# A change to a kernel

A Trainium2 kernel in Tile for eight cores. Each change is traced through the code before it is run; then its result is given, and at the end why.

## The inputs

From the reference program:

~~~python
D_MODEL = 1024
BATCH = 1
SEQ = 1024
DEPTH = 2
GRID_W = 64
CTX_LEN = 256
N_MIXERS = 2
D_RNN = 1024
RG_HEADS = 8
RG_BLOCK = D_RNN // RG_HEADS
RG_CONV = 4
RG_C = 8.0
POOL_WINDOWS = (2, 4, 8, 16)
N_POOL_GROUPS = len(POOL_WINDOWS)
POOL_GROUP = D_MODEL // N_POOL_GROUPS
D_FF = 3 * D_MODEL
FFN_CONV = 3
N_MOD = 6
N_RG_LAYERS = (DEPTH + 1) // 2
N_POOL_LAYERS = DEPTH // 2
EPS = 1e-6
kernel_name = "hybrid_rglru_pool_dit_trunk"
_drawn_inputs = setup_float32
def setup_float32(seed: int = 0) -> dict:
    key = jax.random.key(0)
    ks = iter(jax.random.split(key, 32))
    f32 = jnp.float32
    def nrm(shape, scale):
        return jax.random.normal(next(ks), shape, f32) * scale
    a0 = jax.random.uniform(next(ks), (N_RG_LAYERS, 2, D_RNN), f32, 0.9, 0.999)
    return {
        "x": nrm((BATCH, SEQ, D_MODEL), 1.0),
        "c": nrm((BATCH, D_MODEL), 1.0),
        "ctx": nrm((BATCH, CTX_LEN, D_MODEL), 1.0),
        "c_ctx": nrm((D_MODEL,), 1.0),
        "ada_w": nrm((DEPTH, D_MODEL, N_MOD * D_MODEL), 0.5 * D_MODEL ** -0.5),
        "ada_b": nrm((DEPTH, N_MOD * D_MODEL), 0.01),
        "norm_pre_mix": 1.0 + nrm((DEPTH, D_MODEL), 0.05),
        "norm_post_mix": 1.0 + nrm((DEPTH, D_MODEL), 0.05),
        "norm_pre_ffn": 1.0 + nrm((DEPTH, D_MODEL), 0.05),
        "norm_post_ffn": 1.0 + nrm((DEPTH, D_MODEL), 0.05),
        "rg_w_in": nrm((N_RG_LAYERS, D_MODEL, 2 * D_RNN), D_MODEL ** -0.5),
        "rg_conv_w": nrm((N_RG_LAYERS, RG_CONV, D_RNN), RG_CONV ** -0.5),
        "rg_conv_b": nrm((N_RG_LAYERS, D_RNN), 0.01),
        "rg_gate_a_w": nrm((N_RG_LAYERS, 2, RG_HEADS, RG_BLOCK, RG_BLOCK), RG_BLOCK ** -0.5),
        "rg_gate_a_b": nrm((N_RG_LAYERS, 2, D_RNN), 0.01),
        "rg_gate_x_w": nrm((N_RG_LAYERS, 2, RG_HEADS, RG_BLOCK, RG_BLOCK), RG_BLOCK ** -0.5),
        "rg_gate_x_b": nrm((N_RG_LAYERS, 2, D_RNN), 0.01),
        "rg_lambda": jnp.log(a0) - jnp.log1p(-a0),
        "rg_w_out": nrm((N_RG_LAYERS, D_RNN, D_MODEL), D_RNN ** -0.5),
        "pool_w": nrm((N_POOL_LAYERS, N_POOL_GROUPS, POOL_GROUP, POOL_GROUP), POOL_GROUP ** -0.5),
        "pool_b": nrm((N_POOL_LAYERS, D_MODEL), 0.01),
        "pool_scale": 1.0 + nrm((N_POOL_LAYERS, D_MODEL), 0.1),
        "ffn_w_up": nrm((DEPTH, D_MODEL, 2 * D_FF), D_MODEL ** -0.5),
        "ffn_conv_w": nrm((DEPTH, FFN_CONV, D_FF), FFN_CONV ** -0.5),
        "ffn_conv_b": nrm((DEPTH, D_FF), 0.01),
        "ffn_w_down": nrm((DEPTH, D_FF, D_MODEL), D_FF ** -0.5),
    }
def setup_float32(seed=0):
    import zlib
    import numpy as np
    out = dict(_drawn_inputs(seed))
    spreads = {}
    factors = {'ctx': 4.244,
     'norm_post_mix': 2.679,
     'norm_post_ffn': 2.917,
     'rg_conv_b': 6.093,
     'rg_gate_a_b': 39.289,
     'rg_gate_x_b': 23.543,
     'pool_b': 8.0,
     'ffn_conv_b': 8.0}
    for name, (base, spread) in spreads.items():
        noise = np.random.default_rng([zlib.crc32(name.encode()), seed]).standard_normal(out[name].shape)
        drawn = base * np.exp(spread * noise) if base else spread * noise
        out[name] = __import__('jax').numpy.asarray(drawn.astype(out[name].dtype))
    for name, factor in factors.items():
        out[name] = (out[name] * factor).astype(out[name].dtype)
    return out
def setup_inputs():
    return {k: jnp.asarray(v).astype(jnp.bfloat16) for k, v in setup_float32(0).items()}
~~~

## The kernel

This version passes the check below. Parts that the changes do not touch are left out, as marked.

~~~python
import numpy as np
import concourse.bass as bass
import concourse.tile as tile
from concourse import mybir
from concourse.libnrt import PhysicalAddress, get_dma_mask_from_physical, logical_to_physical_core_id
F32 = mybir.dt.float32
BF = mybir.dt.bfloat16
A = mybir.ActivationFunctionType
OP = mybir.AluOpType
ET = mybir.EngineType
GROUPS = [list(range(8))]
EPS = 1e-6
# ... lines 13 to 18 stand in the diff
        "ctx": (None, S8, None),
        "rg_conv_w": (None, None, S8),
        "rg_conv_b": (None, S8),
        "rg_gate_a_w": (None, None, S8, None, None),
        "rg_gate_x_w": (None, None, S8, None, None),
        "rg_gate_a_b": (None, None, S8),
        "rg_gate_x_b": (None, None, S8),
        "rg_lambda": (None, None, S8),
# ... lines 27 to 29 left out
def pool_tables():
    q = np.zeros((4, 16, 64, 16, 64), np.float32)
    ic = np.zeros((4, 1024), np.float32)
    for g, w in enumerate((2, 4, 8, 16)):
        def band(n):
            t = np.arange(n)
            lo, hi = np.clip(t - w // 2, 0, n), np.clip(t + w // 2, 0, n)
            s = np.arange(n)[:, None]
            return ((s >= lo[None]) & (s < hi[None])).astype(np.float32), (hi - lo).astype(np.float32)
        br, cr = band(16)
        bc, cc = band(64)
# ... lines 41 to 46 left out
def kernel(tc, ins, outs):
# ... lines 48 to 50 left out
    ins = {k: t[tuple(slice(None) for _ in t.shape)] for k, t in ins.items()}
# ... lines 52 to 57 left out
    pid = nc.sync.partition_id()
# ... lines 59 to 61 left out
def body(tc, nc, ins, out, tabs, pid, P):
    v, act, pe, gp, sp = nc.vector, nc.scalar, nc.tensor, nc.gpsimd, nc.sync
    def after(d, on):
        tc.add_manual_dep(
            d.ins, on.ins.name,
            mybir.DependencyInfo(mybir.DependencyClass.Sync, mybir.DependencyReason.DATA),
            reason="order")
        return d
    def pt(shape, dt, name, **kw):
        return P.tile(shape, dt, name=name, **kw)
    class Exchange:
        def __init__(self, outs_):
            self.outs = outs_
            self.cm = tc.collective(replica_groups=GROUPS, shared_outs=outs_, sems=len(outs_))
        def __enter__(self):
            self.cc = self.cm.__enter__()
            return self
        def __exit__(self, *a):
            return self.cm.__exit__(*a)
        def send(self, i, mine, **kw):
            n = self.cc.remote_dma_broadcast_einops(self.outs[i], mine, remote_sem=self.cc.sems[i], **kw)
            self.cc.wait_inc(self.cc.sems[i], n, acquire=[self.outs[i]])
    GATHER = dict(repeat="R p f -> S p R f")
    A2A = dict(rearrange="R p (S f) -> S p R f")
    ident = pt([128, 128], BF, "ident")
    ones_f = pt([128, 128], F32, "ones_f")
    ones_s = pt([128, 128], BF, "ones_s")
    mhalf = pt([128, 1], F32, "mhalf")
# ... lines 90 to 96 stand in the diff
    ada0v = ins["ada_w"][0].rearrange("(k p) n -> p k n", p=128)
    ada1v = ins["ada_w"][1].rearrange("(k p) n -> p k n", p=128)
    wiv = ins["rg_w_in"][0].rearrange("(k p) n -> p k n", p=128)
    arenaA = pt([128, 8192], BF, "arenaA", tag="wd0")
    adaA = arenaA[:, 0:2048].rearrange("p (k n) -> p k n", k=8)
    adaB = arenaA[:, 2048:6144].rearrange("p (k n) -> p k n", k=8)
    ada1 = pt([128, 8192], BF, "arenaB", tag="wd1")[:, 0:6144].rearrange("p (k n) -> p k n", k=8)
# ... lines 104 to 107 left out
        return t.rearrange("p (k n) -> p k n", k=shape[1]) if len(shape) == 3 else t
    winr = carve(0, [128, 8, 128])
    wing = carve(1024, [128, 8, 128])
    wlr = carve(2048, [128, 8, 128])
    wlg = carve(3072, [128, 8, 128])
    wc = carve(4096, [128, 8, 128])
    gw = pt([128, 4, 128], BF, "gw")
# ... lines 115 to 132 stand in the diff
    v.memset(mhalf[:], -0.5)
    v.memset(epsc[:], EPS)
    v.memset(ones_f[:], 1.0)
    v.memset(ones_s[:], 1.0)
# ... lines 137 to 143 stand in the diff
    sq = pt([128, 512], BF, "sq")
    sqb = pt([128, 512], BF, "sqb")
    xhat = pt([128, 1024], BF, "xhat")
    xT = [pt([128, 8, b - a], BF, f"xT{c}") for c, (a, b) in enumerate(CUT)]
    xall = [pt([128, 8, 8, b - a], BF, f"xall{c}") for c, (a, b) in enumerate(CUT)]
    resT = pt([128, 8, 128], BF, "resT")
    x1T = pt([128, 8, 128], BF, "x1T")
    x1 = pt([128, 1024], BF, "x1")
    x2 = None
    wup = [pt([128, 8, 1024], BF, "wup0", tag="wup0")[:, :, 0:768], pt([128, 8, 768], BF, "wup1")]
    w_out = pt([128, 8, 1024], BF, "w_out", tag="big16")
# ... lines 155 to 157 left out
    def small(name, n=1, p=128):
        return pt([p, n], F32, name)
    def by_core(t, c):
        return t.rearrange("p (r t) -> p r t", r=8)[:, :, CUT[c][0]:CUT[c][1]]
    def cols(ps, c):
        return ps[:, 0:8 * (CUT[c][1] - CUT[c][0])]
    def cols_r(ps, c):
        return cols(ps, c).rearrange("p (r i) -> p r i", r=8)
# ... lines 166 to 172 stand in the diff
        m = small(name + "_m", p=n)
        v.tensor_scalar(m[:], parts[0], parts[1], EPS, OP.add, OP.add)
        r = small(name + "_r", p=n)
        gp.tensor_tensor(r[:], m[:], mhalf[0:n, :], OP.pow)
        return r
    def prefetch(func):
        act.activation(junk[:], epsc[:], func)
    def warm(n, ps, on=None):
        for i in range(n):
            m = pe.matmul(ps[:, 0:512], lhsT=ones_s[:], rhs=wz[:], start=True, stop=True)
            if i == 0 and on is not None:
                after(m, on)
    def make_row(name, gate, gain, eng):
        gc = small(name + "_c", 8)
        eng.tensor_tensor(gc[:], gate, gain, OP.mult)
        d = pt([128, 8, 128], F32, name + "_d", tag="rowdiag")
        eng.tensor_tensor(d[:], ident[:].unsqueeze(1).to_broadcast([128, 8, 128]),
                        gc[:].unsqueeze(2).to_broadcast([128, 8, 128]), OP.mult)
        row = pt([128, 1024], F32, name)
        ps = {}
        def spread(h, ps_of):
            ps[h] = ps_of(f"{name}_p{h}")
            pe.matmul(ps[h][:], lhsT=ones_f[:], rhs=d[:, 4 * h:4 * h + 4, :], start=True, stop=True)
        def finish(h):
            act.copy(row[:, 512 * h:512 * h + 512], ps[h][:])
# ... lines 198 to 234 left out
    with tc.sbuf_pool(name="rg", bufs=1) as B, tc.psum_pool(name="smps", bufs=2) as SM:
        def bt(shape, dt, name, **kw):
            return B.tile(shape, dt, name=name, **kw)
        def sm(shape, dt, name):
            return SM.tile(shape, dt, name=name, tag="sm")
# ... lines 240 to 242 left out
        ex = Exchange([gA[:]] + [flat(xall[c]) for c in range(3)] + [flat(call)])
# ... lines 244 to 247 left out
        s0 = [small(f"x0s{h}") for h in range(2)]
        act.activation(sq[:], x_in[:, 0:512], A.Square, scale=1.0 / 32.0, accum_out=s0[0][:])
        sqd = bt([128, 512], BF, "sqd")
        v.scalar_tensor_tensor(sqd[:], x_in[:, 512:1024], 1.0 / 1024.0, x_in[:, 512:1024], OP.mult, OP.mult,
                               accum_out=s0[1][:])
# ... lines 253 to 261 left out
        v.tensor_scalar(xhat[:, 0:512], x_in[:, 0:512], rx[:], None, OP.mult)
        act.activation(xhat[:, 512:1024], x_in[:, 512:1024], A.Copy, scale=rx[:])
        xp = sm([128, 8, 128], BF, "xp")
        for fb in range(8):
            pe.transpose(xp[:, fb, :], xhat[:, 128 * fb:128 * fb + 128], ident[:])
        v.tensor_copy(xT[2][:], xp[:, :, slice(*CUT[2])])
        mps = sm([128, 2, 2], F32, "mpsA")
# ... lines 269 to 272 left out
        mA = bt([128, 4], F32, "mA")
        v.tensor_copy(mA[:], mps[:].rearrange("p i s -> p (i s)"))
        act.copy(xT[1][:], xp[:, :, slice(*CUT[1])])
        v.tensor_copy(xT[0][:], xp[:, :, slice(*CUT[0])])
        ex.send(0, mA[:], **GATHER)
        for c in (2, 1, 0):
            ex.send(1 + c, xT[c][:].rearrange("p k i -> p (k i)"), **GATHER)
        sc0 = [small(f"c0s{h}", p=32) for h in range(2)]
        for h in range(2):
# ... lines 282 to 295 stand in the diff
                        adab(0, 0, 16).unsqueeze(2).to_broadcast([128, 16, 2]), OP.add)
        acol = bt([128, 2, 8], F32, "acol")
        shb = bt([128, 2, 8], BF, "shb")
        v.scalar_tensor_tensor(acol[:, 0], mod0[:, 8:16, 0], 1.0, parA[:, 0:8], OP.add, OP.mult)
        for k in range(8):
            v.tensor_scalar(wlr[:, k, :], winr[:, k, :], acol[:, 0, k:k + 1], None, OP.mult)
        for s in range(2):
            v.tensor_copy(shb[:, s], mod0[:, 0:8, s])
        chat = bt([32, 1024], BF, "chat")
        v.tensor_scalar(chat[:], ctx_in[:], rcx[:], None, OP.mult)
        v.scalar_tensor_tensor(acol[:, 1], mod0[:, 8:16, 1], 1.0, parA[:, 0:8], OP.add, OP.mult)
        cps = sm([128, 8, 32], BF, "cps")
        cT = bt([128, 8, 32], BF, "cT")
# ... lines 309 to 311 left out
        pb = sm([128, 4], F32, "pb")
        zb = bt([128, 4], F32, "zb")
        def z_mm(c):
            for k in range(8):
                z = pe.matmul(cols(rec[c], c), lhsT=wlr[:, k, :], rhs=xall[c][:, :, k, :],
                              start=(k == 0), stop=(k == 7))
            return z
        def z_out(c):
            act.activation(by_core(rlv, c), cols_r(rec[c], c), A.Identity, bias=zb[:, 0:1])
        z_mm(2)
        for s in range(2):
            for k in range(8):
# ... lines 324 to 348 stand in the diff
                after(sp.dma_start(out=gw[:, 2 * d + j, :], in_=ins[key][0, d, 0]), z)
        z_out(1)
        z_mm(0)
        z_out(0)
        for k in range(8):
            z = pe.matmul(rec[3], lhsT=wc[:, k, :], rhs=call[:, :, k, :], start=(k == 0), stop=(k == 7))
        v.tensor_scalar(rc[:, 2:258], rec[3], zb[:, 1:2], None, OP.add)
        after(sp.dma_start(out=adaB, in_=ada0v[:, :, bass.ds(pid * 512 + 2048, 512)]), z)
        after(sp.dma_start(out=wing, in_=wiv[:, :, bass.ds(pid * 128, 128)]), z)
        for o, n, src in (
                (0, 16, ins["norm_post_mix"].rearrange("l (a b) -> (l a) b", b=128)),
                (16, 16, ins["norm_pre_ffn"].rearrange("l (a b) -> (l a) b", b=128)),
                (32, 16, ins["norm_post_ffn"].rearrange("l (a b) -> (l a) b", b=128)),
                (48, 18, ins["ffn_conv_w"].rearrange("l k (m b) -> (l k m) b", b=128)),
                (66, 6, ins["ffn_conv_b"].rearrange("l (m b) -> (l m) b", b=128))):
            after(sp.dma_start(out=rb_[o:o + n, :], in_=src), z)
# ... lines 365 to 371 stand in the diff
                          start=(k == 0), stop=(k == 3))
        act.activation(ub[:, 256:768], cv[0], A.Identity, bias=cb)
        for k in range(4):
            pe.matmul(cv[2], lhsT=dg[:, k, :], rhs=rc[:, k:k + 256], start=(k == 0), stop=(k == 3))
        v.tensor_scalar(ub[:, 768:1280], cv[1], cb, None, OP.add)
        act.activation(ub[:, 0:256], cv[2], A.Identity, bias=cb)
        v.tensor_copy(ub[:, 1280:1536], ub[:, 0:256])
        zpool.__exit__(None, None, None)
        gpool = tc.psum_pool(name="rgps", bufs=2, reuse_waits="tile")
        PS = gpool.__enter__()
        def gate_mm(d, which):
            ps = PS.tile([128, 1536], F32, name=f"gt{d}{which}", tag="big")
            base = 0 if d == 0 else 256
            cuts = (0, 512, 1024, 1280)
            for a, b in zip(cuts, cuts[1:]):
                pe.matmul(ps[:, a:b], lhsT=gw[:, 2 * d + which, :], rhs=ub[:, base + a:base + b],
                          start=True, stop=True)
            return ps
        def gate_act(ps, d, which):
            th = bt([128, 1280], BF if which else F32, f"th{d}{which}", tag=f"thi{d}" if which else "thr")
            act.activation(th[:], ps[:, 0:1280], A.Tanh, scale=0.5, bias=hb[:, 2 * which + d:2 * which + d + 1])
# ... lines 393 to 423 left out
        t0 = tanh_t(0, thr0)
# ... lines 425 to 427 left out
        t1 = tanh_t(1, thr1)
        v0 = v_of(0, q0, t0)
        q1 = q_of(1, a1, v)
        w1 = w_of(1, thi1)
        v1 = v_of(1, q1, t1)
        for k in range(8):
            pe.matmul(pb[:, 2:3], lhsT=wing[:, k, :], rhs=shb[:, 0, k:k + 1], start=(k == 0), stop=(k == 7))
        mB = bt([128, 4], F32, "mB")
        mpsB = sm([128, 4], F32, "mpsB")
        for i in range(4):
            for k in range(8):
                zB = pe.matmul(mpsB[:, i:i + 1], lhsT=adaB[:, k, 128 * i:128 * i + 128], rhs=sil[:, k:k + 1],
                               start=(k == 0), stop=(k == 7))
        gB = bt([128, 8, 4], F32, "gB")
        gM1 = bt([128, 8, 6], F32, "gM1")
        ex = Exchange([gB[:], gM1[:], gya[:]])
        ex.__enter__()
# ... lines 445 to 464 stand in the diff
        def scan_part(d, lo, hi, b, h, a, first):
            if d == 0:
                init = 0.0 if first else h[:, lo - 1:lo]
                return v.tensor_tensor_scan(h[:, lo:hi], a[:, lo:hi], b[:, lo:hi], init, OP.mult, OP.add)
            init = 0.0 if first else h[:, hi:hi + 1]
            s = slice(hi - 1, lo - 1 if lo else None, -1)
            return v.tensor_tensor_scan(h[:, s], a[:, s], b[:, s], init, OP.mult, OP.add)
        m0, m1 = (bt([128, 1280], BF, f"m{d}") for d in range(2))
        h0, h1 = (bt([128, 1280], BF, f"h{d}") for d in range(2))
        act.activation(m0[:, 0:half], v0[:, 0:half], A.Sqrt, scale=0.25)
        act.activation(m1[:, half:1280], v1[:, half:1280], A.Sqrt, scale=0.25)
        act.activation(m0[:, half:1280], v0[:, half:1280], A.Sqrt, scale=0.25)
# ... lines 477 to 488 stand in the diff
        act.copy(resT[:], xrp[:])
        gp.tensor_tensor(mod0[:, 16:48, 0], gB[:].rearrange("p r i -> p (r i)"), adab(0, 16, 32), OP.add)
# ... lines 491 to 506 stand in the diff
        def out_part(lo, hi):
            v.tensor_tensor(ysum[:, lo:hi], h0[:, 256 + lo:256 + hi], h1[:, lo:hi], OP.add)
            v.tensor_tensor(gy[:, lo:hi], ysum[:, lo:hi], gg[:, lo:hi], OP.mult)
        out_part(half, 1024)
        scan_part(1, 0, half, m1, h1, a1, False)
        out_part(0, half)
        ex.send(2, gy[:], **A2A)
# ... lines 514 to 520 stand in the diff
            tc.psum_pool(name="fps", bufs=1, reuse_waits="tile") as PS:
        def ct(shape, dt, name, **kw):
            return C.tile(shape, dt, name=name, **kw)
        def ps_up(name, shape=(128, 512), dt=F32):
# ... lines 525 to 533 stand in the diff
                 else ps_up(f"{name}y2", (128, 8, ns[h])) for h in range(3)]
            msp = [[ps_up(f"{name}ms{h}{i}", (128, ns[h])) for i in range(2)] for h in range(2)]
            msp.append([ps_up(f"{name}ms20", (128, ns[2])), None])
            hs = [slice(a, b) for a, b in CUT]
            t = [dict() for _ in range(3)]
            ex = Exchange([flat(xall[c]) for c in range(3)])
            ex.__enter__()
            def tmp(key, h):
                t[h][key] = ct([128, 8, ns[h]], BF, f"{name}{key}{h}", tag=f"st{key}{h}")
                return t[h][key]
            def mms(h, fbs):
                for fb in fbs:
                    mm(y[h], fb, *CUT[h])
            def mean(h, i, key):
                if msp[h][i] is None:
                    msp[h][i] = ps_up(f"{name}ms{h}{i}", (128, ns[h]))
                for fb in range(8):
                    pe.matmul(msp[h][i][:], lhsT=ones_s[:], rhs=t[h][key][:, fb, :], start=(fb == 0), stop=(fb == 7))
            def rs(h, i):
                l = ct([128, 64], F32, f"{name}l{h}{i}", tag=f"stl{h}{i}")[:, 0:ns[h]]
                act.activation(l, msp[h][i][:], A.Ln, bias=epsc[:])
                r = ct([128, 64], BF, f"{name}r{h}{i}", tag=f"str{h}{i}")[:, 0:ns[h]]
                act.activation(r, l, A.Exp, scale=-0.5)
                return r.unsqueeze(1).to_broadcast([128, 8, ns[h]])
            def square(key, h, src):
                return act.activation(tmp(key, h)[:], src, A.Square, scale=1.0 / 32.0)
            def gain(h):
                return v.tensor_tensor(tmp("yg", h)[:], y[h][:], gcol[:].unsqueeze(2).to_broadcast([128, 8, ns[h]]),
                                       OP.mult)
            def combine(h, r):
                tt = tmp("t", h)
                v.tensor_tensor(tt[:], t[h]["yg"][:], r, OP.mult)
                v.tensor_tensor(xnew[:, :, hs[h]], tt[:], xres[:, :, hs[h]], OP.add)
            def send(h, r):
                v.tensor_tensor(xT[h][:], xnew[:, :, hs[h]], r, OP.mult)
                ex.send(h, xT[h][:].rearrange("p k i -> p (k i)"), **GATHER)
# ... lines 570 to 578 left out
            g1 = gain(1)
# ... lines 580 to 598 left out
            def step2():
                mean(2, 1, "sb")
                send(2, rs(2, 1))
                ex.__exit__(None, None, None)
            return [step0, step1, None, step2]
        def to_tokens(src, dst, name):
            ps = ps_up(name, (128, 1024), BF)
# ... lines 606 to 608 left out
        def ffn(l, wd, load_wd, ubias, name, steps):
            wf = wup[l]
            ub = [ct([128, 1026], BF, f"{name}u{m}", tag=f"ub{m}") for m in range(3)]
            vb = [ct([128, 1024], BF, f"{name}v{m}", tag=f"vb{m}") for m in range(3)]
# ... lines 613 to 615 left out
            def up(j, c, nload):
                ps = ps_up(f"{name}up{j}{c}")
# ... lines 618 to 622 left out
            def evac(ps, j, c):
                dst = ub[j][:, 1:1025] if j < 3 else vb[j - 3][:]
# ... lines 625 to 629 left out
            def conv(m, mid=None):
                o = 66 + 3 * l + m
                c1 = ct([128, 1024], BF, f"{name}c1{m}", tag="c1", bufs=2)
# ... lines 633 to 650 left out
            for j in range(6):
# ... lines 652 to 654 left out
                steps = steps[1:]
# ... lines 656 to 658 left out
            ps = [up(j, 2, 1) for j in range(6)]
            rv = [ct([128, 8, 128], BF, f"{name}ra{m}", tag=f"ra{m}") for m in range(3)]
            with Exchange([t[:] for t in rv]) as ex:
                evac(ps[0], 0, 2)
                c0 = conv(0)
                evac(ps[1], 1, 2)
                gelu(0, c0)
                c1 = conv(1)
                evac(ps[2], 2, 2)
                gelu(1, c1)
                evac(ps[3], 3, 2)
                c2 = conv(2, lambda: glu(0, ex))
                evac(ps[4], 4, 2)
                glu(1, ex)
                gelu(2, c2)
                evac(ps[5], 5, 2)
                act.preload_act_table_set(LNEXP)
                glu(2, ex)
            return rv
        def down_tok(rv, wd, name):
            y = ps_y(name + "y")
            for m in range(3):
                for h in range(2):
                    for r in range(8):
                        i = pe.matmul(y[h][:], lhsT=rv[m][:, r, :], rhs=wd[m][:, r, 512 * h:512 * h + 512],
                                      start=(m == 0 and r == 0), stop=(m == 2 and r == 7))
# ... lines 685 to 728 stand in the diff
        rv = ffn(0, wd0, load_wd0, ubias0, "f0", steps)
        y, first = down_tok(rv, wd0, "f0")
        grp = pid // 2
        Q = pt([128, 8, 1024], BF, "Q", tag="big16")
        qv = tabs["q"][bass.ds(grp, 1)].rearrange("g (s p) n -> p (g s) n", p=128)
        for q in range(4):
            after(sp.dma_start(out=Q[:, 2 * q:2 * q + 2], in_=qv[:, 2 * q:2 * q + 2]), first)
        load_up(1, first)
        onehot = ct([128, 8], F32, "onehot")
        after(sp.dma_start(out=onehot[:], in_=tabs["oh"][bass.ds(pid, 1)].to_broadcast([128, 8])), first)
        ic = pt([128, 1024], F32, "ic", tag="rowdiag")
        after(sp.dma_start(out=ic[:], in_=tabs["ic"][bass.ds(grp, 1)].to_broadcast([128, 1024])), first)
        amod = small("amod", 8)
        v.scalar_tensor_tensor(amod[:], mcols(1, 1), 1.0, parA[:, 8:16], OP.add, OP.mult)
        wps = ps_up("wps4")
        warm(5, wps)
# ... lines 745 to 761 stand in the diff
        with Exchange([xr[:], pr[:]]) as ex:
            ex.send(0, xhat[:], **A2A)
            x2p = ps_up("x2p", (128, 8, 128), BF)
            for fb in range(8):
                pe.transpose(x2p[:, fb, :], x2[:, 128 * fb:128 * fb + 128], ident[:])
            act.copy(resT[:], x2p[:])
            warm(6, wps)
            upb1(v)
            ohm = ct([128, 8], F32, "ohm")
            asel = ct([128, 1], F32, "asel")
            v.tensor_tensor(ohm[:], onehot[:], amod[:], OP.mult)
            v.reduce_sum(asel[:], ohm[:], axis=mybir.AxisListType.X)
            gm1 = small("gm1", 8)
            v.tensor_tensor(gm1[:], mcols(1, 2), parB[:, 8:16], OP.mult)
            wd1, load_wd1 = down_pieces(1)
            pw = ct([128, 8, 256], BF, "pw")
            psc = ct([128, 1024], BF, "psc")
            pbr = ct([1, 1024], BF, "pbr")
            up_fold(1, (6, 7))
            for n, (lo, hi) in enumerate(((0, 512), (512, 896), (896, 1024))):
                ps = ps_up(f"pq{n}")[:, 0:hi - lo]
                for s in range(8):
                    i = pe.matmul(ps, lhsT=xr[:, s, :], rhs=Q[:, s, lo:hi], start=(s == 0), stop=(s == 7))
                    if n == 0 and s == 0:
                        after(sp.dma_start(out=pw[:], in_=ins["pool_w"][0].rearrange("g (k p) n -> p (g k) n", p=128)), i)
                        after(sp.dma_start(out=psc[:], in_=ins["pool_scale"].to_broadcast([128, 1024])), i)
                        after(sp.dma_start(out=pbr[:], in_=ins["pool_b"]), i)
                v.scalar_tensor_tensor(pT[:, lo:hi], ps, asel[:], ic[:, lo:hi], OP.mult, OP.mult)
            ex.send(1, pT[:], **A2A)
            wps = ps_up("wps5")
            warm(7, wps)
            pws = ct([128, 8, 256], BF, "pws")
            v.tensor_tensor(pws[:].rearrange("p (g k) n -> p g k n", k=2), pw[:].rearrange("p (g k) n -> p g k n", k=2),
                            psc[:].rearrange("p (g n) -> p g n", g=4).unsqueeze(2).to_broadcast([128, 4, 2, 256]), OP.mult)
            v.tensor_tensor(pbs[0:1, :], pbr[:], psc[0:1, :], OP.mult)
        gate3 = []
        def mm_pool(y, fb, lo, hi):
            pe.matmul(y[:, fb, :], lhsT=pbs[:, 128 * fb:128 * fb + 128], rhs=ones_s[:, lo:hi], start=True, stop=False)
            for k in range(2):
                b = 2 * (fb // 2) + k
                gate3.append(pe.matmul(y[:, fb, :], lhsT=pws[:, b, 128 * (fb % 2):128 * (fb % 2) + 128],
# ... lines 803 to 864 stand in the diff
~~~

## The check

Each version is built for the chip and then run in the instruction-level simulator with its race detector on. The run must end, and the outputs must be finite and agree with the reference within bounds. A version can fail by a data race, a semaphore race, a deadlock, NaN or inf, wrong values, a read of memory that it has not written, or a refusal by the build. The simulator fills memory that was never written with NaN and refuses most reads of bytes that still belong to an earlier tile. Tile gives a tile its slot at its first write; tiles of one tag take their slots in the order in which the code first writes them, while other ready work may be reordered; a deadlock over slots is found when the kernel is built. The race detector takes semaphore waits and drains, with what follows from them, as order. Queue order serves between TensorE's matmuls and transposes, except in the row-tile case below; on another engine it does not order a compute instruction's write after an earlier compute instruction's read, whatever the distance. It also counts as data races, when nothing orders them, two engines on one PSUM bank and 32-partition quadrant, reads included; two matmuls from different row tiles of one tiling mode into one bank and quadrant; and two Pool instructions in which different Q7 cores both read or both write the same 16 partitions, the cores being counted from each operand's start partition. A wait on an engine's compute instruction covers its earlier compute instructions. Most reads of SBUF or PSUM bytes last written under another tensor's name are refused, padding included.

## Change 1, to the kernel above

~~~diff
--- before.py
+++ after.py
@@ -13,6 +13,7 @@
 LNEXP = "natural_log_exp_and_others"
 S8 = ("core_a", "core_b", "hbm")
 CUT = ((0, 24), (24, 72), (72, 128))
+PIECE = ((0, 80), (80, 128))
 def input_shard_spec():
     return {
         "x": (None, S8, None),
@@ -90,7 +91,8 @@
     epsc = pt([128, 1], F32, "epsc")
     junk = pt([128, 1], F32, "junk")
     r0 = pt([16, 128], BF, "r0")
-    ra_ = pt([123, 128], BF, "ra_")
+    ra_ = pt([112, 128], BF, "ra_")
+    rs_ = pt([11, 128], BF, "rs_")
     rb_ = pt([72, 128], BF, "rb_")
     x_in = pt([128, 1024], BF, "x_in")
     ctx_in = pt([128, 1024], BF, "ctx_in", tag="x2")[0:32, :]
@@ -115,18 +117,18 @@
     sp.dma_start(out=x_in[:], in_=ins["x"][0])
     sp.dma_start(out=r0[0:8, :], in_=ins["c"][0].rearrange("(a b) -> a b", b=128))
     sp.dma_start(out=r0[8:16, :], in_=ins["c_ctx"].rearrange("(a b) -> a b", b=128))
+    sp.dma_start(out=ra_[0:16, :], in_=ins["norm_pre_mix"].rearrange("l (a b) -> (l a) b", b=128))
+    sp.dma_start(out=ra_[16:112, :], in_=ins["ada_b"].rearrange("l (a b) -> (l a) b", b=128))
     sp.dma_start(out=ctx_in, in_=ins["ctx"][0])
     sp.dma_start(out=adaA, in_=ada0v[:, :, bass.ds(pid * 256, 256)])
     sp.dma_start(out=winr, in_=wiv[:, :, bass.ds(pid * 128 + 1024, 128)])
     for o, n, src in (
-            (0, 16, ins["norm_pre_mix"].rearrange("l (a b) -> (l a) b", b=128)),
-            (27, 96, ins["ada_b"].rearrange("l (a b) -> (l a) b", b=128)),
-            (16, 4, ins["rg_conv_w"][0]),
-            (20, 1, ins["rg_conv_b"]),
-            (21, 2, ins["rg_gate_a_b"][0]),
-            (23, 2, ins["rg_gate_x_b"][0]),
-            (25, 2, ins["rg_lambda"][0])):
-        act.dma_start(out=ra_[o:o + n, :], in_=src)
+            (0, 4, ins["rg_conv_w"][0]),
+            (4, 1, ins["rg_conv_b"]),
+            (5, 2, ins["rg_gate_a_b"][0]),
+            (7, 2, ins["rg_gate_x_b"][0]),
+            (9, 2, ins["rg_lambda"][0])):
+        sp.dma_start(out=rs_[o:o + n, :], in_=src)
     gp.memset(ident[:], 0.0)
     gp.affine_select(out=ident[:], in_=ident[:], compare_op=OP.not_equal, fill=1.0, base=0,
                      pattern=[[-1, 128]], channel_multiplier=1)
@@ -137,7 +139,8 @@
     wz = pt([128, 512], BF, "wz")
     v.memset(wz[:], 0.0)
     act.activation(junk[:], epsc[:], A.Tanh)
-    parA = pt([128, 123], F32, "parA")
+    parA = pt([128, 112], F32, "parA")
+    parS = pt([128, 11], F32, "parS")
     parB = pt([128, 72], F32, "parB")
     sil = pt([128, 16], BF, "sil")
     silv = sil[:].rearrange("p (s k) -> p k s", s=2)
@@ -166,7 +169,7 @@
     def halves(t):
         return [t[:, 0:512], t[:, 512:1024]]
     def adab(l, o, n):
-        return parA[:, 27 + 48 * l + o:27 + 48 * l + o + n]
+        return parA[:, 16 + 48 * l + o:16 + 48 * l + o + n]
     def mcols(l, j):
         return mod0[:, 8 * j:8 * j + 8, 0] if l == 0 else mod1[:, 8 * j:8 * j + 8]
     def pool_rstd(parts, n, name):
@@ -282,14 +285,12 @@
             act.activation((sq, sqb)[h][0:32, :], ctx_in[:, 512 * h:512 * h + 512], A.Square, scale=1.0 / 32.0,
                            accum_out=sc0[h][:])
         rcx = pool_rstd([sc0[0][:], sc0[1][:]], 32, "c0")
-        p1 = sm([128, 123], BF, "p1")
+        p1 = sm([128, 112], BF, "p1")
         wps = zt("wps")
-        pe.transpose(p1[:], ra_[:], ident[0:123, 0:123])
+        pe.transpose(p1[:], ra_[:], ident[0:112, 0:112])
         v.tensor_copy(parA[:], p1[:])
-        warm(7, wps)
+        warm(6, wps)
         spl = bt([128, 2], F32, "spl")
-        act.activation(spl[:], parA[:, 25:27], A.Softplus, scale=-1.0)
-        prefetch(A.Tanh)
         rl = bt([128, 1027], BF, "rl")
         rc = bt([128, 259], BF, "rc")
         v.tensor_tensor(mod0[:, 0:16, :], gA[:].rearrange("p r (i s) -> p (r i) s", s=2),
@@ -324,25 +325,30 @@
                 pe.matmul(pb[:, s:s + 1], lhsT=winr[:, k, :], rhs=shb[:, s, k:k + 1], start=(k == 0), stop=(k == 7))
         for fb in range(8):
             pe.transpose(cps[:, fb, :], chat[:, 128 * fb:128 * fb + 128], ident[0:32, 0:32])
+        p2 = sm([128, 11], BF, "p2")
+        pe.transpose(p2[:], rs_[:], ident[0:11, 0:11])
         v.tensor_copy(zb[:, 0:2], pb[:, 0:2])
         v.tensor_copy(cT[:], cps[:])
+        v.tensor_copy(parS[:], p2[:])
         ex.send(4, cT[:].rearrange("p k i -> p (k i)"), **GATHER)
         ex.__exit__(None, None, None)
         for k in range(8):
             v.tensor_scalar(wc[:, k, :], winr[:, k, :], acol[:, 1, k:k + 1], None, OP.mult)
         cl = bt([128, 2], F32, "cl")
         cln = bt([128, 2], F32, "cln")
-        v.tensor_scalar(cl[:], spl[:], 4.0, None, OP.mult)
-        v.tensor_scalar(cln[:], spl[:], -4.0, None, OP.mult)
         hb = bt([128, 4], F32, "hb")
-        v.tensor_scalar(hb[:], parA[:, 21:25], 0.5, None, OP.mult)
+        v.tensor_scalar(hb[:], parS[:, 5:9], 0.5, None, OP.mult)
         dg = bt([128, 4, 128], BF, "dg")
         for k in range(4):
-            v.tensor_scalar(dg[:, k, :], ident[:], parA[:, 16 + k:17 + k], None, OP.mult)
+            v.tensor_scalar(dg[:, k, :], ident[:], parS[:, k:k + 1], None, OP.mult)
         for t, n in ((rl, 1027), (rc, 259)):
             v.memset(t[:, 0:2], 0.0)
             v.memset(t[:, n - 1:n], 0.0)
+        v.tensor_scalar(cl[:], spl[:], 4.0, None, OP.mult)
+        v.tensor_scalar(cln[:], spl[:], -4.0, None, OP.mult)
         z_out(2)
+        act.activation(spl[:], parS[:, 9:11], A.Softplus, scale=-1.0)
+        prefetch(A.Tanh)
         z = z_mm(1)
         for d in range(2):
             for j, key in enumerate(("rg_gate_a_w", "rg_gate_x_w")):
@@ -365,7 +371,7 @@
         load_up(0, z)
         cv = [zt("cv0"), zt("cv1"), rec[1][:, 0:256]]
         ub = bt([128, 1536], BF, "ub")
-        cb = parA[:, 20:21]
+        cb = parS[:, 4:5]
         for n in range(2):
             for k in range(4):
                 pe.matmul(cv[n], lhsT=dg[:, k, :], rhs=rl[:, k + 512 * n:k + 512 * n + 512],
@@ -445,20 +451,26 @@
         act.copy(mB[:], mpsB[:])
         ex.send(0, mB[:], **GATHER)
         wov = ins["rg_w_out"][0].rearrange("(k p) n -> p k n", p=128)
+        for q in range(2):
+            after(sp.dma_start(out=ada1[:, 4 * q:4 * q + 4], in_=ada1v[:, 4 * q:4 * q + 4, bass.ds(pid * 768, 768)]), zB)
         for q in range(4):
             after(sp.dma_start(out=w_out[:, 2 * q:2 * q + 2, :], in_=wov[:, 2 * q:2 * q + 2, :]), zB)
         gpt = PS.tile([128, 1536], F32, name="gps", tag="big")
         gps = [gpt[:, 512 * c:512 * c + 512] for c in range(3)]
         for c in range(3):
             for k in range(8):
-                zg = pe.matmul(cols(gps[c], c), lhsT=wlg[:, k, :], rhs=xall[c][:, :, k, :], start=(k == 0), stop=(k == 7))
-        for q in range(2):
-            after(sp.dma_start(out=ada1[:, 4 * q:4 * q + 4], in_=ada1v[:, 4 * q:4 * q + 4, bass.ds(pid * 768, 768)]), zg)
+                pe.matmul(cols(gps[c], c), lhsT=wlg[:, k, :], rhs=xall[c][:, :, k, :], start=(k == 0), stop=(k == 7))
         xrp = sm([128, 8, 128], BF, "xrp")
         for fb in range(8):
             pe.transpose(xrp[:, fb, :], x_in[:, 128 * fb:128 * fb + 128], ident[:])
         pB = sm([128, 72], BF, "pB")
         pe.transpose(pB[:], rb_[:], ident[0:72, 0:72])
+        mm1 = bt([128, 6], F32, "mm1")
+        mps1 = PS.tile([128, 512], F32, name="mps1", tag="big")
+        for i in range(6):
+            for k in range(8):
+                pe.matmul(mps1[:, i:i + 1], lhsT=ada1[:, k, 128 * i:128 * i + 128], rhs=sil[:, k:k + 1],
+                          start=(k == 0), stop=(k == 7))
         half = 640
         def mul_w(d, lo, hi, b, w, eng=v):
             eng.tensor_tensor(b[:, lo:hi], b[:, lo:hi], w[:, lo:hi], OP.mult)
@@ -477,12 +489,14 @@
         act.activation(m1[:, 0:half], v1[:, 0:half], A.Sqrt, scale=0.25)
         v.tensor_copy(zb[:, 2:3], pb[:, 2:3])
         act.copy(parB[:], pB[:])
+        act.copy(mm1[:], mps1[:, 0:6])
         mul_w(0, 0, half, m0, w0)
         scan_part(0, 0, half, m0, h0, a0, True)
         mul_w(1, half, 1280, m1, w1, gp)
         mul_w(0, half, 1280, m0, w0)
         scan_part(0, half, 1280, m0, h0, a0, False)
         mul_w(1, 0, half, m1, w1, gp)
+        ex.send(1, mm1[:], **GATHER)
         gg = bt([128, 1024], BF, "gg")
         for c in range(3):
             act.activation(by_core(gg[:], c), cols_r(gps[c], c), A.Gelu_apprx_tanh, bias=zb[:, 2:3])
@@ -491,16 +505,10 @@
         ubias0, upb0 = up_bias(0, shift_col(0), sm([128, 512], F32, "ub0"))
         upb0(act)
         Gf, Gf_spread, Gf_done = make_row("Gf0", mcols(0, 5), parB[:, 32:40], gp)
-        mm1 = bt([128, 6], F32, "mm1")
-        mps1 = PS.tile([128, 512], F32, name="mps1", tag="big")
-        for i in range(6):
-            for k in range(8):
-                pe.matmul(mps1[:, i:i + 1], lhsT=ada1[:, k, 128 * i:128 * i + 128], rhs=sil[:, k:k + 1],
-                          start=(k == 0), stop=(k == 7))
-        act.copy(mm1[:], mps1[:, 0:6])
-        ex.send(1, mm1[:], **GATHER)
+        for h in range(2):
+            Gf_spread(h, lambda n: sm([128, 512], F32, n))
         wps = PS.tile([128, 1536], F32, name="wps2", tag="big")
-        warm(7, wps)
+        warm(2, wps)
         scan_part(1, half, 1280, m1, h1, a1, True)
         ysum = bt([128, 1024], BF, "ysum")
         gy = bt([128, 1024], BF, "gy")
@@ -514,7 +522,11 @@
         ex.__exit__(None, None, None)
         gp.tensor_tensor(mod1[:], gM1[:].rearrange("p r i -> p (r i)"), adab(1, 0, 48), OP.add)
         sh1 = shift_col(1)
+        Gf_done(0)
+        Gf_done(1)
         act.preload_act_table_set(LNEXP)
+        gm = small("gm0", 8)
+        v.tensor_tensor(gm[:], mcols(0, 2), parB[:, 0:8], OP.mult)
         up_fold(0, ())
         gpool.__exit__(None, None, None)
     with tc.sbuf_pool(name="ffn", bufs=1, reuse_waits="tile") as C, \
@@ -525,9 +537,6 @@
             return PS.tile(list(shape), dt, name=name, tag="up", bufs=6)
         def ps_y(name, shape=(128, 512)):
             return [PS.tile(list(shape), F32, name=f"{name}{h}", tag="y", bufs=2) for h in range(2)]
-        def rsq(dst, src, bias):
-            act.activation(dst, src, A.Ln, bias=bias)
-            act.activation(dst, dst, A.Exp, scale=-0.5)
         def stage_feat(name, mm, gcol, xres, xnew, loads, fill):
             ns = [b - a for a, b in CUT]
             y = [PS.tile([128, 8, ns[h]], F32, name=f"{name}y{h}", tag="y", bufs=2) if h < 2
@@ -685,44 +694,15 @@
                         if m == 0 and h == 0 and r == 0:
                             first = i
             return y, first
-        def rms_tok(parts, name):
-            s = [small(f"{name}{h}") for h in range(2)]
-            parts[0](s[0])
-            e = small(name + "e")
-            v.tensor_scalar(e[:], s[0][:], EPS, None, OP.add)
-            parts[1](s[1])
-            r = small(name + "r")
-            act.activation(r[:], s[1][:], A.Ln, bias=e[:])
-            act.activation(r[:], r[:], A.Exp, scale=-0.5)
-            return r
-        def stage_tok(name, y, row, xres, xnew, post=None):
-            yg = ct([128, 1024], F32, name + "yg", tag="yg")
-            def part(h):
-                def f(s):
-                    i = act.activation((sq, sqb)[h][:], y[h][:], A.Square, scale=1.0 / 32.0, accum_out=s[:])
-                    after(v.tensor_tensor(halves(yg)[h], y[h][:], halves(row)[h], OP.mult), i)
-                return f
-            r = rms_tok([part(0), part(1)], name + "y")
-            for h in range(2):
-                v.scalar_tensor_tensor(halves(xnew)[h], halves(yg)[h], r[:], halves(xres)[h], OP.mult, OP.add)
-                if post is not None:
-                    post(h)
-        gm = small("gm0", 8)
-        v.tensor_tensor(gm[:], mcols(0, 2), parB[:, 0:8], OP.mult)
         gate1 = []
         def mm_out(y, fb, lo, hi):
             for r in range(8):
                 gate1.append(pe.matmul(y[:, fb, :], lhsT=w_out[:, r, 128 * fb:128 * fb + 128],
                                        rhs=gya[:, r, lo:hi], start=(r == 0), stop=(r == 7)))
         wd0, load_wd0 = down_pieces(0)
-        steps = stage_feat("T1", mm_out, gm, resT, x1T, lambda: load_wd0(2, gate1[0]),
-                           lambda: [Gf_spread(h, ps_up) for h in range(2)])
+        steps = stage_feat("T1", mm_out, gm, resT, x1T, lambda: load_wd0(2, gate1[0]), lambda: None)
         def step4():
             to_tokens(x1T, x1, "x1p")
-        def step2():
-            Gf_done(0)
-            Gf_done(1)
-        steps[2] = step2
         steps.append(step4)
         pbs = ct([128, 1024], BF, "pbs")
         gp.memset(pbs[:], 0.0)
@@ -745,17 +725,32 @@
         ub1, upb1 = up_bias(1, sh1, ps_up("ub1"))
         warm(5, wps)
         x2 = pt([128, 1024], BF, "x2", tag="x2")
-        s2 = [small(f"x2s{h}") for h in range(2)]
-        def post2(h):
-            act.activation((sq, sqb)[h][:], halves(x2)[h], A.Square, scale=1.0 / 32.0, accum_out=s2[h][:])
-        stage_tok("T2", y, Gf, x1, x2, post2)
-        e2 = small("e2")
-        v.tensor_scalar(e2[:], s2[0][:], EPS, None, OP.add)
-        r2 = small("r2")
-        act.activation(r2[:], s2[1][:], A.Ln, bias=e2[:])
-        act.activation(r2[:], r2[:], A.Exp, scale=-0.5)
-        v.tensor_scalar(xhat[:, 0:512], x2[:, 0:512], r2[:], None, OP.mult)
-        act.activation(xhat[:, 512:1024], x2[:, 512:1024], A.Copy, scale=r2[:])
+        yg = ct([128, 1024], F32, "T2yg", tag="yg")
+        sy, sx = ([small(f"T2s{n}{h}") for h in range(2)] for n in "yx")
+        for h in range(2):
+            i = act.activation((sq, sqb)[h][:], y[h][:], A.Square, scale=1.0 / 32.0, accum_out=sy[h][:])
+            after(v.tensor_tensor(halves(yg)[h], y[h][:], halves(Gf)[h], OP.mult), i)
+            if h == 0:
+                ey = small("T2ey")
+                v.tensor_scalar(ey[:], sy[0][:], EPS, None, OP.add)
+        def rstd(name, src, bias):
+            r = small(name)
+            act.activation(r[:], src, A.Ln, bias=bias)
+            act.activation(r[:], r[:], A.Exp, scale=-0.5)
+            return r
+        r = rstd("T2r", sy[1][:], ey[:])
+        t0 = ct([128, 512], BF, "T2t", tag="T2t")
+        act.activation(t0[:], halves(yg)[0], A.Copy, scale=r[:])
+        v.scalar_tensor_tensor(halves(x2)[1], halves(yg)[1], r[:], halves(x1)[1], OP.mult, OP.add)
+        v.tensor_tensor(halves(x2)[0], t0[:], halves(x1)[0], OP.add)
+        act.activation(sqb[:], halves(x2)[1], A.Square, scale=1.0 / 32.0, accum_out=sx[1][:])
+        v.scalar_tensor_tensor(sq[:], halves(x2)[0], 1.0 / 1024.0, halves(x2)[0], OP.mult, OP.mult,
+                               accum_out=sx[0][:])
+        ex_ = small("T2ex")
+        act.activation(ex_[:], sx[1][:], A.Identity, bias=epsc[:])
+        r2 = rstd("T2r2", sx[0][:], ex_[:])
+        v.tensor_scalar(xhat[:, 0:768], x2[:, 0:768], r2[:], None, OP.mult)
+        act.activation(xhat[:, 768:1024], x2[:, 768:1024], A.Copy, scale=r2[:])
         xr = ct([128, 8, 128], BF, "xr")
         pr = ct([128, 8, 128], BF, "pr")
         pT = ct([128, 1024], BF, "pT")
@@ -803,62 +798,92 @@
                                        rhs=pr[:, b, lo:hi], start=False, stop=(k == 1)))
         steps = stage_feat("T3", mm_pool, gm1, resT, x1T, lambda: load_wd1(2, gate3[0]),
                            lambda: warm(5, ps_up("wps6")))
+        ev = [pt([128, 8, 1024], BF, "ev0", tag="big16"), pt([128, 8, 1024], BF, "ev1", tag="wup0")]
+        xres = (x1, x2)
+        def step4():
+            for h, (lo, hi) in enumerate(PIECE):
+                gp.memset(ev[h][0:hi - lo], 0.0)
+                ps = ps_up(f"x3p{h}", (128, 1024), BF)
+                for fb in range(8):
+                    pe.transpose(ps[0:hi - lo, 128 * fb:128 * fb + 128], x1T[:, fb, lo:hi], ident[:])
+                act.copy(xres[h][0:hi - lo, :], ps[0:hi - lo, :])
+        steps.append(step4)
         rv = ffn(1, wd1, load_wd1, ub1, "f1", steps)
         gm3 = small("gm3", 8)
         v.tensor_tensor(gm3[:], mcols(1, 5), parB[:, 40:48], OP.mult)
-        y = ps_y("y4", (128, 8, 64))
-        msp = [ps_up(f"ms4{h}", (128, 64)) for h in range(2)]
+        np_ = [hi - lo for lo, hi in PIECE]
+        y = [[t[:, 0:4 * np_[0]].rearrange("p (k i) -> p k i", k=4) for t in ps_y("y4")],
+             [ps_up(f"y4b{g}")[:, 0:4 * np_[1]].rearrange("p (k i) -> p k i", k=4) for g in range(2)]]
+        ms = [ps_up(f"ms4{h}", (128, 1)) for h in range(2)]
+        xop = [[ps_up(f"xo0{g}", (128, 512), BF) for g in range(2)], None]
         def clear(h):
-            pe.matmul(y[h][:].rearrange("p k i -> p (k i)"), lhsT=wz[:, 0:128], rhs=wz[:], start=True, stop=False)
+            for g in range(2):
+                pe.matmul(y[h][g].rearrange("p k i -> p (k i)"), lhsT=wz[:, 0:128], rhs=wz[:, 0:4 * np_[h]],
+                          start=True, stop=False)
         def down(h, m, fbs):
             for fb in fbs:
                 for r in range(8):
-                    pe.matmul(y[h][:, fb, :], lhsT=wd1[m][:, r, 128 * fb:128 * fb + 128],
-                              rhs=rv[m][:, r, 64 * h:64 * h + 64], start=False, stop=(m == 2 and fb == 7 and r == 7))
-        yg4, xo, xT4 = {}, {}, {}
-        ev0 = pt([128, 8, 1024], BF, "ev0", tag="big16")[0:64]
-        ev1 = pt([128, 8, 1024], BF, "ev1", tag="wup0")[0:64]
+                    pe.matmul(y[h][fb // 4][:, fb % 4, :], lhsT=wd1[m][:, r, 128 * fb:128 * fb + 128],
+                              rhs=rv[m][:, r, slice(*PIECE[h])], start=False,
+                              stop=(m == 2 and fb % 4 == 3 and r == 7))
         def head(h):
-            s_ = ct([128, 1024], BF, f"T4sa{h}", tag="c1", bufs=2)[:, 0:512].rearrange("p (k i) -> p k i", k=8)
-            i = act.activation(s_, y[h][:], A.Square, scale=1.0 / 32.0)
-            yg4[h] = ct([128, 1024], BF, f"T4yg{h}", tag="g", bufs=2)[:, 0:512].rearrange("p (k i) -> p k i", k=8)
-            xT4[h] = ct([128, 1024], BF, f"T4x{h}", tag=f"vb{h}")[:, 0:512].rearrange("p (k i) -> p k i", k=8)
-            after(v.tensor_tensor(yg4[h], y[h][:], gm3[:].unsqueeze(2).to_broadcast([128, 8, 64]), OP.mult), i)
-            return s_
-        def mean4(h, s_):
+            n = 8 * np_[h]
+            fold = lambda t: t[:, 0:n].rearrange("p (k i) -> p k i", k=8)
+            sa = fold(ct([128, 1024], BF, f"T4sa{h}", tag="c1", bufs=2))
+            yg_ = fold(ct([128, 1024], BF, f"T4yg{h}", tag="g", bufs=2))
+            def gain(g):
+                return v.tensor_tensor(yg_[:, 4 * g:4 * g + 4], y[h][g],
+                                       gm3[:, 4 * g:4 * g + 4].unsqueeze(2).to_broadcast([128, 4, np_[h]]), OP.mult)
+            def square(g):
+                return act.activation(sa[:, 4 * g:4 * g + 4], y[h][g], A.Square, scale=1.0 / 32.0)
+            s0 = square(0)
+            g1 = gain(1)
+            after(square(1), g1)
+            after(gain(0), s0)
+            return sa, yg_
+        def finish(h, sa, yg_):
+            n = np_[h]
+            if xop[h] is None:
+                xop[h] = [PS.tile([128, 512], BF, name=f"xo{h}{g}", tag="y", bufs=2) for g in range(2)]
             for fb in range(8):
-                pe.matmul(msp[h][:], lhsT=ones_s[:], rhs=s_[:, fb, :], start=(fb == 0), stop=(fb == 7))
-            l_ = ct([128, 64], F32, f"T4l{h}", tag=f"stl{h}0")
-            act.activation(l_[:], msp[h][:], A.Ln, bias=epsc[:])
-            r_ = ct([128, 64], BF, f"T4r{h}", tag=f"str{h}0")
-            act.activation(r_[:], l_[:], A.Exp, scale=-0.5)
-            v.tensor_tensor(yg4[h], yg4[h], r_[:].unsqueeze(1).to_broadcast([128, 8, 64]), OP.mult)
-            v.tensor_tensor(xT4[h], yg4[h], x1T[:, :, 64 * h:64 * h + 64], OP.add)
-        def tokens4(h):
-            xo[h] = (x1, x2)[h][0:64, :]
-            for q in range(2):
-                ps = ps_up(f"xo{h}{q}", (128, 1024), BF)
-                for fb in range(4):
-                    pe.transpose(ps[0:64, 128 * fb:128 * fb + 128], xT4[h][:, 4 * q + fb, :], ident[:])
-                (act.copy, v.tensor_copy)[q](halves(xo[h])[q], ps[0:64, 0:512])
-        ov = out[0].rearrange("(r h p) n -> h p r n", r=8, h=2)
-        with Exchange([ev0, ev1]) as ex:
-            def collect(h):
-                tokens4(h)
-                ex.send(h, xo[h], **GATHER)
-                sp.dma_start(out=ov[h], in_=(ev0, ev1)[h])
-            clear(0)
-            down(0, 0, range(8))
-            down(0, 1, range(8))
-            clear(1)
-            down(1, 0, range(4))
-            down(0, 2, range(8))
-            s_ = head(0)
-            down(1, 0, range(4, 8))
-            mean4(0, s_)
-            down(1, 1, range(8))
-            collect(0)
-            down(1, 2, range(8))
-            s_ = head(1)
-            mean4(1, s_)
-            collect(1)
+                pe.matmul(ms[h][0:n, :], lhsT=sa[:, fb, :], rhs=ones_s[:, 0:1], start=(fb == 0), stop=(fb == 7))
+            for g in (1, 0):
+                for k in range(4):
+                    pe.transpose(xop[h][g][0:n, 128 * k:128 * k + 128], yg_[:, 4 * g + k, :], ident[:])
+            r = small(f"T4r{h}")[0:n, :]
+            act.activation(r, ms[h][0:n, :], A.Ln, bias=epsc[0:n, :])
+            act.activation(r, r, A.Exp, scale=-0.5)
+            xo = ct([128, 1024], BF, f"T4x{h}", tag=f"vb{h}")[0:n, :]
+            xr_ = halves(xres[h][0:n, :])
+            t1 = ct([128, 512], BF, f"T4t{h}", tag="T2t")[0:n, :]
+            act.activation(t1, xop[h][1][0:n, :], A.Copy, scale=r)
+            v.scalar_tensor_tensor(halves(xo)[0], xop[h][0][0:n, :], r, xr_[0], OP.mult, OP.add)
+            v.tensor_tensor(halves(xo)[1], t1, xr_[1], OP.add)
+            return xo
+        clear(0)
+        clear(1)
+        for m in range(3):
+            down(0, m, range(8))
+        part = head(0)
+        down(1, 0, range(6))
+        xo = [finish(0, *part)]
+        down(1, 0, range(6, 8))
+        down(1, 1, range(8))
+        down(1, 2, range(8))
+        xo.append(finish(1, *head(1)))
+        dst = [ev[h][0:np_[h]] for h in range(2)]
+        with tc.collective(replica_groups=GROUPS, shared_outs=dst, sems=2) as cc:
+            for arm in tc.SwitchCoreId([ET.Pool], n=256):
+                rank = arm.logical % 8
+                phys = [logical_to_physical_core_id(arm.logical - rank + q, arm.node_id_4, trn_type="TRN2")
+                        for q in range(8)]
+                mask = [get_dma_mask_from_physical(p, phys[0]) for p in phys]
+                to = PhysicalAddress.from_phys(phys[0])
+                for h in range(2):
+                    cc.remote_dma(dst[h][:, rank], xo[h], remote_sem=cc.sems[h], pid=to.pnc,
+                                  routing_id=to.rid, dma_engine_mask=mask[rank])
+                    if rank == 0:
+                        cc.wait_inc(cc.sems[h], sum(bin(m).count("1") for m in mask), acquire=[dst[h]])
+            ov = out[0].rearrange("(r t) n -> t r n", r=8)
+            for h in range(2):
+                sp.dma_start(out=ov[slice(*PIECE[h])], in_=dst[h])
~~~

### Trace

1. The hunks, in order.
- Constants: `PIECE = ((0, 80), (80, 128))` is added.
- Parameter staging: `ra_` goes from 123 to 112 rows, and `rs_` [11,128] is new.
- Loads: all of these now go out on `sp`, in two `ra_` pieces and five `rs_` pieces.
- `parA` shrinks to [128,112], `parS` [128,11] is new, and the `adab` base goes from 27 to 16.
- `p1` becomes 112 wide, the warm count falls to 6, and the early `Softplus` into `spl` with its `prefetch` is deleted.
- `p2` (tag `sm`, bufs 2) and its copy to `parS` are added; `cl`/`cln` move below the memsets; `Softplus` and `prefetch` go after `z_out(2)`.
- `cb` reads `parS[:, 4:5]`.
- The `ada1` loads now follow `zB`; `mm1`/`mps1` (tag `big`) move before the scans, and send 1 moves up.
- `Gf_spread` and `Gf_done` move into the rg scope on `sm` tiles; `gm` moves there too.
- `rsq`, `rms_tok` and `stage_tok` go; the T2 stage is written inline with `yg`, `t0`, `sy`, `sx`.
- The tail works on pieces of 80 and 48 tokens: `ev`, `y`, `ms`, `xop`, `finish`, and a `cc.remote_dma` gather.

2. Row indices. `ra_[0:16]` holds 16 rows of `norm_pre_mix` and `ra_[16:112]` holds 2·48 = 96 rows of `ada_b`, which makes 112. `adab(1, 0, 48)` reads 16+48 = 64 to 112, the last column of `parA`. In `rs_` the rows are conv_w 0–3, conv_b 4, gate_a_b 5–6, gate_x_b 7–8 and lambda 9–10. The readers are `parS[:, k:k + 1]`, `parS[:, 4:5]`, `parS[:, 5:9]` and `parS[:, 9:11]`, and each agrees. Every row of both staging tiles is loaded before its transpose. Closed.

3. The `sm` slots around `p2`. First writes run `p1`, `pb`, `cps`, `p2`, with two slots. `pb` stays live until `v.tensor_copy(zb[:, 2:3], pb[:, 2:3])`, far below. Can `p2` get a slot? `cps` has one reader, `v.tensor_copy(cT[:], cps[:])`. It is written after the `p2` transpose in the code, yet it needs only the eight `cps` transposes. It runs on the Vector engine and does not depend on `p2`, so it can run while `p2` waits, and then it frees the slot. `v.tensor_copy(parS[:], p2[:])` frees `p2` for `mpsB`. No cycle.

4. `spl`: who writes it, and when? The tile is made by `spl = bt([128, 2], F32, "spl")` in the pool `rg`, bufs 1. The old writer stood directly under that line: `act.activation(spl[:], parA[:, 25:27], A.Softplus, scale=-1.0)`. The diff removes it. The new text, in order, is:
 - `v.tensor_scalar(hb[:], parS[:, 5:9], 0.5, None, OP.mult)`
 - the `dg` loop, k = 0 to 3
 - the memsets of `rl` and `rc`
 - `v.tensor_scalar(cl[:], spl[:], 4.0, None, OP.mult)`
 - `v.tensor_scalar(cln[:], spl[:], -4.0, None, OP.mult)`
 - `z_out(2)`
 - `act.activation(spl[:], parS[:, 9:11], A.Softplus, scale=-1.0)`

 Does any write of `spl` precede the two reads? None is printed. The omitted lines just before `pb` are also unchanged by the diff, and in the old code the only printed writer was the deleted activation.

5. Could scheduling put the `Softplus` first? Tile derives dependencies from the access history in traced order. When `cl` is traced, `spl` has no earlier writer, so there is no read-after-write edge. The later activation instead becomes a write after those two reads, an edge that holds it behind them. On every schedule that respects it, the reads come first. Moreover the tile gets its slot at its first write, and these reads have no write before them: they touch either a tile with no slot or bytes that nobody wrote under the name `spl`. The loop or branch that might repeat the block does not exist, as the code is straight-line. So `cl` and `cln` are formed from unwritten memory, and the correct `spl` values are computed afterwards without any printed reader. This is a certain failure.

6. Downstream effect. `cl` and `cln` are given no later write in the printed lines; the decay expressions that would consume them are left out. If the read itself were let through, the NaN fill would sit in `cl`. That is the same fault observed later, and the check names the read of never-written memory first.

7. `ada1` and `mps1`. `ada1` is a view of `arenaB`, tag `wd1`, and its loads now follow `zB` instead of `zg`; the matmuls on `ada1[:, k, ...]` come after them in the code and get the edge. In tag `big` (2 bufs of three banks), `gps` takes one slot and `mps1` the other, after the gate tiles are read. `act.copy(mm1[:], mps1[:, 0:6])` frees it before `wps2`. No cycle.

8. `Gf_spread` on `sm`. `ub0`, `Gf0_p0` and `Gf0_p1` follow each other over two slots. `Gf0_p1` waits for the `ub0` reader, `upb0(act)`, which precedes it. `Gf_done` frees both later. Closed.

9. The T2 stage. `sq` and `sqb` are whole [128,512] tiles. `after(v.tensor_tensor(...), i)` keeps Vector behind ScalarE on each `y[h]` bank, the separation the Trainium skill's PSUM page asks for. `ey` reads `sy[0]` after its accumulation. The Vector `scalar_tensor_tensor` reads SBUF only.

10. The tail's PSUM. Tag `up` has six slots: two `y4b`, two `ms4`, two `xo0`. Tag `y` has two, reused by `xo1` after `head(0)` has read `y[0]`. For 80 tokens the width is 4·80 = 320 fp32, and for 48 it is 192, both inside one bank. `clear` covers those columns with `start=True`, and later matmuls use `start=False`, as the page's accumulation rule wants. In `head`, `square(0)` and `gain(1)` run on different banks, and each second access has an `after`. `finish` reads one PSUM tensor per Vector instruction. Nothing found.

11. The gather. `dst[h][:, rank]` is [80,1024] or [48,1024], the shape of `xo[h]`, and `gp.memset(ev[h][0:hi - lo], 0.0)` covers the same rows. The increment count of `cc.remote_dma` against the mask bits rests on builder behaviour that is not printed.

12. Weighing. The one certain fault is the order of `cl`/`cln` against `Softplus`: Vector reads `spl` before any instruction has written it, with no dependence that could correct it. It stands early in the kernel, before the exchanges of the scan phase and the tail. It should be met first, as a read of memory never written. NaN is the alternative label, should the read be let through.

Verdict before the run: it reads memory that it has not written, or goes out of bounds (chance of passing: 3 in 100).

### Result

The version read memory that it had not written, or went out of bounds.

~~~text
concourse.bass_interp.WorkerFailure: Worker process crashed during simulation: 1 (exit code 1), 2 (exit code 1), 3 (exit code 1), 4 (exit code 1), 5 (exit code 1), 6 (exit code 1), 7 (exit code 1), 8 (exit code 1)
Worker 1 raised RuntimeError: Attempt to read data for sbuf tensor spl_252 (id: 59) accessed memory that's uninitialized
(The other workers' errors are in this exception's `raised`, and on stderr.)
~~~

## Why change 1 failed

Another version passed the same check. Against the failing version:

~~~diff
--- before.py
+++ after.py
@@ -344,11 +344,11 @@
         for t, n in ((rl, 1027), (rc, 259)):
             v.memset(t[:, 0:2], 0.0)
             v.memset(t[:, n - 1:n], 0.0)
-        v.tensor_scalar(cl[:], spl[:], 4.0, None, OP.mult)
-        v.tensor_scalar(cln[:], spl[:], -4.0, None, OP.mult)
         z_out(2)
         act.activation(spl[:], parS[:, 9:11], A.Softplus, scale=-1.0)
         prefetch(A.Tanh)
+        v.tensor_scalar(cl[:], spl[:], 4.0, None, OP.mult)
+        v.tensor_scalar(cln[:], spl[:], -4.0, None, OP.mult)
         z = z_mm(1)
         for d in range(2):
             for j, key in enumerate(("rg_gate_a_w", "rg_gate_x_w")):
~~~

The message names `spl`: "Attempt to read data for sbuf tensor spl_252 (id: 59) accessed memory that's uninitialized". In the version that passed before the change, `act.activation(spl[:], parA[:, 25:27], A.Softplus, scale=-1.0)` stood directly under the tile's creation, above both readers, and protected them. The change deleted it. It put the new Softplus, fed by `parS[:, 9:11]`, after `z_out(2)`, while `v.tensor_scalar(cl[:], spl[:], 4.0, None, OP.mult)` and the matching `cln` line stayed above it.

Tile records dependencies in traced order. The reads therefore have no earlier writer to wait for, and the Softplus becomes a write that comes after them. Straight-line code offers no earlier pass that could fill the tile. The deciding rule, that unwritten memory may as a rule not be read, comes from the check and the message.

The repair's only hunk puts the `cl` and `cln` lines below the Softplus and `prefetch(A.Tanh)`. Each read then follows a write that supplies its value, so this is a cure and not a silenced check. A chip would be harmed too (not run): by the code's order `cl` and `cln` would take whatever bytes lay there, and the Softplus result would come too late for them.

The trace in hindsight. Steps 4 and 5 decided it: the removed writer, the two reads, then the late Softplus, with no edge that could turn the order round. The result confirms the read as the first failure, which step 6 ranked ahead of NaN.



Step 11 left the mask count open; the passing version keeps those lines and passed, which settles that doubt for the simulator only. Step 6 rested on left-out consumers of `cl`.

To carry over. When a change moves a producer down to a later source, as here from `parA` to `parS`, list every reader of the produced tile and check that each one stands below the new write in the code.
